# A change to a kernel

A Trainium2 kernel in raw Bass. Each change is traced through the code before it is run; then its result is given, and at the end why.

## The inputs

From the reference program:

~~~python
D_MODEL = 1024
BATCH = 1
SEQ = 512
DEPTH = 1
NSA_HEADS = 8
NSA_KV_HEADS = 2
NSA_HEAD_DIM = 64
NSA_GROUP = NSA_HEADS // NSA_KV_HEADS
NSA_WIDTH = NSA_HEADS * NSA_HEAD_DIM
CMP_BLOCK = 32
CMP_STRIDE = 16
SLC_BLOCK = 64
SLC_TOPK = 16
WINDOW = 512
Q_BLOCK = 128
FORCE_SCORE = 1e4
NEG_INF = -1e30
RWKV_HEADS = 8
RWKV_HEAD_DIM = 64
RWKV_WIDTH = RWKV_HEADS * RWKV_HEAD_DIM
DECAY_RANK = 64
ICLR_RANK = 64
VRES_RANK = 32
GATE_RANK = 128
LNX_EPS = 1e-5 * RWKV_HEAD_DIM
D_FF = 2816
CONV_WIDTH = 3
EPS = 1e-6
NSA_Q_COLS = NSA_WIDTH
NSA_KV_COLS = NSA_KV_HEADS * NSA_HEAD_DIM
NSA_GATE_COLS = NSA_HEADS * 3
RWKV_SPLITS = (RWKV_WIDTH, RWKV_WIDTH, RWKV_WIDTH, DECAY_RANK, ICLR_RANK, GATE_RANK)
RWKV_COLS = sum(RWKV_SPLITS)
MERGE_COLS = 2 * D_MODEL
IN_SPLITS = (NSA_Q_COLS, NSA_KV_COLS, NSA_KV_COLS, NSA_KV_COLS, NSA_KV_COLS, NSA_KV_COLS, NSA_KV_COLS, NSA_GATE_COLS, RWKV_COLS, MERGE_COLS)
IN_COLS = sum(IN_SPLITS)
N_ATT_GROUPS = 3
ATT_HEADS_PER_GROUP = 4
def setup_inputs(seed=0):
    out = dict(first_inputs(seed))
    for name, value in second_inputs(seed + 1).items():
        if name != "x":
            out[name + "_2"] = value
    return out
def setup_inputs(seed=0):
    import zlib
    import numpy as np
    out = dict(_drawn_inputs(seed))
    spreads = {}
    factors = {'qk_gain': 3.752,
     'rwkv_k_k': 14.975,
     'rwkv_ln_b': 3.709,
     'conv_b_2': 8.0,
     'mlstm_i_bias_2': 64.0,
     'ffn2_pre_g_2': 2.734,
     'ffn2_post_g_2': 3.935}
    for name, (base, spread) in spreads.items():
        noise = np.random.default_rng([zlib.crc32(name.encode()), seed]).standard_normal(out[name].shape)
        drawn = base * np.exp(spread * noise) if base else spread * noise
        out[name] = __import__('jax').numpy.asarray(drawn.astype(out[name].dtype))
    for name, factor in factors.items():
        out[name] = (out[name] * factor).astype(out[name].dtype)
    return out
~~~

## The kernel

This version passes the check below. Parts that the changes do not touch are left out, as marked.

~~~python
from contextlib import ExitStack
import numpy as np
import concourse.bass as bass
from concourse import mybir
F32 = mybir.dt.float32
F32R = mybir.dt.float32r
ACT = mybir.ActivationFunctionType
ALU = mybir.AluOpType
AX = mybir.AxisListType
T = 512
D = 1024
KD = D // 128
FF = 2816
KF = FF // 128
# ... lines 15 to 17 left out
NH, NG, DH = 8, 2, 64
NC = 31
A_UNITS = 11
R_TILES = 14
M_TILES = 16
LNX_EPS = 1e-5 * 64
DECAY = float(np.exp(-0.5))
STAGES = [("nsa", A_UNITS), ("rwkv_merge", R_TILES + M_TILES), ("proj", 8), ("out1", 8),
# ... lines 26 to 33 left out
PARAMS = [("norm_mix", 8), ("norm_ffn", 8), ("mu", 14), ("w0", 4), ("a0", 4), ("k_k", 4), ("k_a", 4),
# ... lines 35 to 37 left out
COL = {}
_n = 0
for _name, _count in PARAMS:
    COL[_name] = _n
    _n += _count
NPAR = _n
# ... lines 44 to 50 stand in the diff
        self.at, self.turn, self.per = at, turn, per
        self.slot = at % 2
    def value(self, more=0):
        n = self.at + more
        return n if self.turn is None else self.turn * self.per + n
    def half(self):
        n = self.at // 2
        return n if self.turn is None else self.turn * (self.per // 2) + n
    def __add__(self, n):
        return Index(self.at + n, self.turn, self.per)
def build_program(nc, io):
    ctx = ExitStack()
    def sb(name, shape, dt=F32, scope=ctx):
        return scope.enter_context(nc.sbuf_tensor(name, shape, dt))
    sems = {}
    def sem(name):
        if name not in sems:
            sems[name] = ctx.enter_context(nc.semaphore(name))
        return sems[name]
    with ctx:
# ... lines 71 to 76 left out
        tmp = sb("tmp", [128, 8, T])
        par = sb("par", [128, NPAR])
# ... lines 79 to 81 left out
        sel = sb("sel", [128, 8])
        rst = sb("rst", [128, T])
        eps, lnx_eps = sel[:, 3:4], sel[:, 4:5]
        psum = ctx.enter_context(nc.psum_tensor("psum", [128, 8, 512], F32))
        z1 = ExitStack()
        zm = sb("zm", [128, R_TILES + M_TILES, T + 1], scope=z1)
        masks1 = sb("masks1", [128, 512 + 128 + 128 + 512 + 256], scope=z1)
        causal = masks1[:, 0:512]
# ... lines 90 to 95 stand in the diff
        blocks_flat = blocks[:].rearrange("p c l n -> p (c l n)")
        s_cmp, pt_cmp = blocks_flat[:, 0:1024], blocks_flat[:, 1024:2048]
        s_cmp5 = s_cmp.rearrange("p (b i g n) -> p b i g n", b=TB, i=4, g=NG)
        att_s = [[tmp[:, 4 * par_ + n] for n in range(4)] for par_ in range(2)]
        att_pt = [blocks_flat[:, 512 * n:512 * n + 512] for n in range(4)]
# ... lines 101 to 121 left out
        sq_nsa = [zm[:, 24 + n, 1:] for n in range(6)]
        o_nsa, o_rwkv = x[:, 0:4], x[:, 4:8]
        nsa.close()
        rw = ExitStack()
        a_t = sb("a_t", [128, 4, T], scope=rw)
        dw = sb("dw", [128, 4, T], scope=rw)
        g_t = sb("g_t", [128, 4, T], scope=rw)
        lora = sb("lora", [128, 2, 512], scope=rw)
        tm_all = sb("tm", [128, 4, 3, 128], scope=rw)
        wm2 = sb("wm", [128, 2, 2, 192], scope=rw)
        inv = sb("inv", [128, 2, 2, 64], scope=rw)
        dd = sb("dd", [128, 2, 2, 2, 64], scope=rw)
        de = sb("de", [128, 2, 2, 2, 64], scope=rw)
        gt = sb("gt", [128, 2, 2, 64], scope=rw)
# ... lines 136 to 142 stand in the diff
        z_k = zm[:, 4:8].rearrange("p a t -> p (a t)")
        z_rank = zm[:, 12:14].rearrange("p a t -> p (a t)")
        lora_flat = lora[:].rearrange("p a t -> p (a t)")
        sc = [t.rearrange("p (h n) -> p h n", h=2) for t in (z_k[:, 0:640], z_k[:, 640:1280], z_k[:, 1280:1920],
                                                             z_rank[:, 0:640])]
# ... lines 148 to 150 left out
        rw.close()
# ... lines 152 to 155 left out
        z1.close()
# ... lines 157 to 211 left out
        p2 = psum[:, 2]
# ... lines 213 to 216 left out
        p7 = psum[:, 7]
        ML_AT = ((0, 512), (512, 896), (1024, 1280), (896, 1024))
        ml_s_ps = (psum[:, 5], psum[:, 6, 0:384], psum[:, 7, 0:256], psum[:, 6, 384:512])
        def half(n):
            return slice(64 * n, 64 * n + 64)
        def tok(n):
            return slice(128 * n, 128 * n + 128)
# ... lines 224 to 235 left out
        def col(name, n=0):
            return par[:, bass.ds(COL[name] + n, 1)]
# ... lines 238 to 269 left out
        def _(pool):
# ... lines 271 to 280 left out
            def residual(m, ks):
                for k in ks:
                    pool.wait_ge(sem("post_scaled"), KD * m + k + 1)
                    pool.tensor_tensor(x[:, k], x[:, k], tmp[:, k], ALU.add).then_inc(sem("x_added"), 1)
# ... lines 285 to 293 left out
        def _(pe):
            def mm(out, lhsT, rhs, start=True, stop=True):
                return pe.matmul(out, lhsT, rhs, start=start, stop=stop)
# ... lines 297 to 306 left out
            def open_bank(o):
                if o.at >= 2 or o.turn is not None:
                    pe.wait_ge(sem(f"freed{o.slot}"), o.half())
# ... lines 310 to 325 left out
            def stat_of_acc(a):
                pe.wait_ge(sem("acc_done"), 9 * a + 9)
                mm(p2, ones, acc[:]).then_inc(sem("stat_sum"), 1)
# ... lines 329 to 364 left out
            pe.wait_ge(sem("head_squared"), 1)
# ... lines 366 to 387 left out
            pe.wait_ge(sem("head_root"), 1)
# ... lines 389 to 455 left out
            def loop_part(t, ks):
# ... lines 457 to 459 left out
                if ks[0] == 0:
                    open_unit(w)
                    pe.wait_ge(sem(f"freed{(w + -1).slot}"), (w + -1).half() + 1)
# ... lines 463 to 488 left out
                loop_part(t, range(4, 8))
                nsa_pv(t)
            nsa_back(15)
            pe.wait_ge(sem("nsa_out"), 16)
# ... lines 493 to 503 stand in the diff
                    pe.wait_ge(sem("lora_g_taken"), c - 1)
# ... lines 505 to 521 stand in the diff
                last.then_inc(sem("head_spread"), 1)
            for c in (23, 24, 25):
                merge_unit(c)
            def turn_chunk(n):
                i, c = n // 4, n % 4
                if n:
                    pe.wait_ge(sem("wm_ready"), n)
                for q, src in enumerate((a_t[:, i], tmp[:, 2 * i], dw[:, i], zm[:, 8 + i])):
                    last = pe.transpose(p2[:, tok(q)], src[:, tok(c)], ident[:])
                last.then_inc(sem("tr_done"), 1)
            def chunk_scores(n):
                i = n // 4
                bt, kt, ar = a_t[:, i], dw[:, i], tmp[:, 2 * i:2 * i + 2]
                if n:
                    pe.wait_ge(sem("sc_ready"), n)
                for a, lhs in enumerate((bt, kt)):
# ... lines 538 to 646 left out
            pe.wait_ge(sem("prepared"), 4)
# ... lines 648 to 687 left out
            def pair_sums(i):
# ... lines 689 to 691 left out
                mm((p2, p4)[i % 2], blk64[:], o_rwkv[:, i]).then_inc(sem("y_mean"), 1)
                if i >= 2:
                    pe.wait_ge(sem("bonus_made"), i - 1)
                mm((p3, p5)[i % 2], blk64[:], zm[:, i, 0:T]).then_inc(sem("bonus_mm"), 1)
            def pair_var(i):
                pe.wait_ge(sem("head_squared"), i + 6)
                if i == 2:
                    pe.wait_ge(sem("head_root"), 4)
# ... lines 700 to 768 left out
            for i in range(2):
                for q in range(2):
# ... lines 771 to 773 left out
                    def v_blocks(n):
                        slot = (162 + 11 * hh + 6 + n) % 2
                        pe.wait_ge(sem(f"freed{slot}"), (ou + 6 + n).half() + 1)
# ... lines 777 to 807 left out
                    def att_back(r):
                        pe.wait_ge(sem("att_normed"), 4 * hh + r + 1)
                        pe.wait_ge(sem("att_out"), 4 * hh + r)
                        pe.transpose(p2[:, 0:128], att_on[:], ident[:]).then_inc(sem("att_back"), 1)
# ... lines 812 to 837 left out
            def mlstm_head(i, more):
                gu, ou = Index(238, i, 10), Index(206, i, 10)
                def val_blocks(n):
                    slot = n % 2
                    pe.wait_ge(sem(f"freed{slot}"), (ou + 4 + n).half() + 1)
# ... lines 843 to 909 left out
        def _(act):
            def high_part(g):
                act.wait_ge(sem(f"raw_in{g.slot}"), (g.half() + 1) * 16)
                if g.at >= 2 or g.turn is not None:
                    act.wait_ge(sem("unit_used"), g.value(-1))
                act.activation(w_hi[:, g.slot], raw[:, g.slot], ACT.Copy).then_inc(sem("hi_ready"), 1)
# ... lines 916 to 918 left out
            def stat_root(r):
                act.wait_ge(sem("stat_sum"), r + 1)
                act.activation(p3, p2, ACT.Sqrt, bias=eps, scale=1.0 / D).then_inc(sem("stat_root"), 1)
            def round_x(gains, k):
                act.activation(h_hi[:, k], x[:, k], ACT.Copy, scale=col(gains, k)).then_inc(sem("rounded"), 1)
            def square_x(k):
                act.activation(tmp[:, k], x[:, k], ACT.Square).then_inc(sem("squared"), 1)
# ... lines 926 to 941 left out
            def square_u(n, m):
                act.wait_ge(sem(f"freed{m % 2}"), m // 2 + 1)
                return act.activation(sq_nsa[n], u[:, m], ACT.Square)
            for c in range(3, 10):
                high_part(Index(c))
                if c < 7:
                    last = square_u(c - 3, c - 3)
                    if c == 6:
                        last.then_inc(sem("head_squared"), 1)
# ... lines 951 to 962 left out
            act.activation(rq[:, 0:32], p2[:, 0:32], ACT.Sqrt, bias=eps, scale=1.0 / DH).then_inc(sem("head_root"), 1)
            high_part(Index(11))
            act.wait_ge(sem("cmp_keys"), 1)
            act.activation(k_cmp[:, 1, 0:NC], k_cmp[:, 0, 0:NC], ACT.Square).then_inc(sem("cmp_act"), 1)
            act.wait_ge(sem("key_sum"), 1)
            act.activation(rq[:, 32:48], p7[:, 0:16], ACT.Sqrt, bias=eps, scale=1.0 / DH).then_inc(sem("key_root"), 1)
# ... lines 969 to 972 left out
            high_part(Index(13))
            act.wait_ge(sem("nsa_tm"), 1)
            act.activation(v_win[:, :, :, 0:DH], p4.rearrange("p (b g d) -> p b g d", b=TB, g=NG), ACT.Copy)
            act.activation(gate_tm[:], p2.rearrange("p (b n) -> p b n", b=TB)[:, :, 0:24], ACT.Sigmoid)\
                .then_inc(sem("gates_ready"), 1)
            high_part(Index(14))
# ... lines 979 to 982 left out
            high_part(Index(15))
            act.wait_ge(sem("cmp_mm"), 5)
            act.activation(pt_cmp[:, 0:512], p2, ACT.Copy).then_inc(sem("cmp_pt"), 1)
            def nsa_exp(t):
                i, b = t // 4, t % 4
                for g in range(NG):
                    act.wait_ge(sem("nb_ready"), 2 * t + g + 1)
                    for r in range(2):
                        p = att_s[t % 2][2 * g + r][:, 0:128 * b + 128]
                        at = 8 * i + 2 * b + g
                        last = act.activation(p, p, ACT.Exp, bias=soft_nb[:, t % 2, g, r:r + 1],
                                              scale=q_scale[:, at:at + 1])
                    last.then_inc(sem("exp_done"), 1)
            def slc_copy(t, g):
                n = 128 * (t % 4) + 128
                act.wait_ge(sem("probs_tm"), 2 * t + g + 1)
                if t:
                    act.wait_ge(sem("pv_done"), t)
                act.activation(att_pt[2 * g][:, 0:n], p6[:, 0:n], ACT.Copy).then_inc(sem("pt_slc_ready"), 1)
# ... lines 1002 to 1007 stand in the diff
                slc_copy(t, 0)
                if t:
                    nsa_store(t - 1)
                slc_copy(t, 1)
                if t < 15:
# ... lines 1013 to 1048 stand in the diff
                act.wait_ge(sem("tr_done"), n + 1)
                act.activation(tm[k][:, 0], p2[:, 0:128], ACT.Copy, scale=-1.0)
                act.activation(wm[k][:, :, 0:64], p2[:, 128:256].rearrange("p (h k) -> p h k", h=2), ACT.Copy)
                act.activation(tm[k][:, 1:3].rearrange("p a n -> p (a n)"), p2[:, 256:512], ACT.Copy)\
                    .then_inc(sem("tm_ready"), 1)
            def squares(n, late):
                act.wait_ge(sem("power_mm"), 7 * (n // 2) + (5 if late else 1))
                act.activation(dd[:].rearrange("p c h a n -> p (c h a n)"), p7, ACT.Copy)\
                    .then_inc(sem("power_ready"), 1)
            def part_of_p7(a):
                return p7.rearrange("p (c a n) -> p c a n", c=4, a=2)[:, :, a]
            def fourths(n, late):
                act.wait_ge(sem("power_mm"), 7 * (n // 2) + (6 if late else 2))
                act.activation(de[:, :, :, 0].rearrange("p c h n -> p (c h) n"), part_of_p7(1), ACT.Copy)\
                    .then_inc(sem("power_ready"), 1)
            def near_applied(n):
                act.wait_ge(sem("power_mm"), 7 * (n // 2) + 4)
                act.activation(de[:, :, :, 1].rearrange("p c h n -> p (c h) n"), part_of_p7(0), ACT.Copy)\
                    .then_inc(sem("power_ready"), 1)
                act.wait_ge(sem("inv_ready"), 3 * n + 4)
                for p in range(2):
                    last = act.activation(wm_pair[n // 2 % 2][:, p, :, 0:128],
                                          (p5, p6)[p][:, 0:384].rearrange("p (h n) -> p h n", h=2)[:, :, 0:128], ACT.Copy)
# ... lines 1072 to 1084 left out
            def center_square(i):
                act.wait_ge(sem("yc_made"), i + 1)
                act.activation(tmp[:, 2 * i], o_rwkv[:, i], ACT.Square).then_inc(sem("head_squared"), 1)
            def var_root(i):
                act.wait_ge(sem("head_sum"), (i | 1) + 3)
                act.activation(rs[:, 32 + 8 * i:40 + 8 * i], p7[:, 8 * i:8 * i + 8], ACT.Sqrt, bias=lnx_eps,
                               scale=1.0 / DH).then_inc(sem("head_root"), 1)
# ... lines 1092 to 1104 left out
            for k in range(KD):
                act.activation(h_hi[:, k], x[:, k], ACT.Copy).then_inc(sem("rounded"), 1)
            act.wait_ge(sem("freed0"), 21)
            act.wait_ge(sem("freed1"), 20)
            for n in range(4):
                v = zm[:, R_TILES + 4 * n:R_TILES + 4 * n + 4, 1:]
                act.activation(v, v, ACT.Sigmoid).then_inc(sem("merge_sig"), 1)
            act.wait_ge(sem("h_ready"), 16)
            act.dma_start(x[:], io["x"]).then_inc(sem("x_back"), 16)
            def round_y(yset, stage):
                with act.Fori(0, 4) as i:
                    for c in range(2):
                        wait_apart("merged", 8 * yset + 2 * i + c + 1, "lora_in")
# ... lines 1118 to 1124 left out
            def tile_hi(r, a, gains, o, i, c):
                ob = Index(o + c, i, 2)
                act.wait_ge(sem("acc_done"), 9 * a + 1 + 2 * i + c)
                wait_apart(f"freed{ob.slot}", ob.half() + 1, "x_back")
# ... lines 1129 to 1131 left out
                act.activation(sq[:, ob.slot], xt, ACT.Square).then_inc(sem("squared"), 1)
            def square_f(o, last, i, c):
                ob = Index(o + c, i, 2)
                act.wait_ge(sem("unit_used"), last.value(1))
                act.activation(sq[:, ob.slot], psum[:, ob.slot], ACT.Square).then_inc(sem("squared"), 1)
# ... lines 1137 to 1160 left out
            def ffn_act(f, up, o):
                with act.Fori(0, KF) as i:
                    gb, ub = Index(o, i, 2), Index(o + 1, i, 2)
                    if f == 0:
                        for c in range(2):
                            ob = (gb, ub)[c]
                            wait_apart(f"normed{ob.slot}", Index(c, i, 2).half() + 1, "x_back")
                            act.activation(tmp[:, c], psum[:, ob.slot], ACT.Copy,
                                           scale=col("ffn_conv", 4 * KF + c + 2 * i)).then_inc(sem("scaled"), 1)
                            high_part(Index(FIRST[up] + 2 + c, i, 2))
                            if c == 0:
                                wait_apart(f"freed{ob.slot}", ob.half() + 1, "x_back")
                                act.activation(tmp[:, 2], tmp[:, 0], ACT.Silu).then_inc(sem("silu_done"), 1)
                    else:
                        act.wait_ge(sem(f"freed{gb.slot}"), gb.half() + 1)
# ... lines 1176 to 1179 left out
                    act.activation(tile_of(hid_hi, i), tmp[:, 3], ACT.Copy).then_inc(sem("hid_rounded"), 1)
# ... lines 1181 to 1203 left out
            act.activation(rows[0:4, 1], rows[0:4, 1], ACT.Exp, scale=-1.0).then_inc(sem("row_a"), 1)
            act.wait_ge(sem("row_a"), 2)
            act.activation(rows[0:4, 1], rows[0:4, 1], ACT.Ln, bias=sel[0:4, 2:3]).then_inc(sem("row_a"), 1)
            for i in range(2):
                for q in range(2):
# ... lines 1209 to 1214 left out
                    def att_exp(r):
                        act.wait_ge(sem("att_nb"), 4 * hh + r + 1)
                        act.activation(att_p[:, r % 2], att_p[:, r % 2], ACT.Exp, bias=att_small[:, r % 2, 3:4],
                                       scale=128 ** -0.5).then_inc(sem("att_exp"), 1)
# ... lines 1219 to 1225 left out
                    for r in range(4):
# ... lines 1227 to 1230 left out
                        act.activation(att_pT[:, 0:512], p6, ACT.Copy).then_inc(sem("att_pt_a"), 1)
# ... lines 1232 to 1236 left out
            act.activation(em_row, em_row, ACT.Exp, scale=-1.0).then_inc(sem("row_a"), 1)
            with act.Fori(0, 4) as i:
                gu, ou = Index(238, i, 10), Index(206, i, 10)
                for c in range(8):
                    slot = c % 2
                    if c < 4:
# ... lines 1243 to 1245 left out
                        act.activation(ml_qk[:, c], psum[:, slot], ACT.Identity, bias=col("conv_b", t),
                                       scale=col("conv_w", t + 48)).then_inc(sem("ml_scaled"), 1)
                        act.wait_ge(sem(f"freed{slot}"), (ou + c).half() + 1)
                        act.activation(ml_qk[:, c], ml_qk[:, c], ACT.Silu).then_inc(sem("ml_q_ready"), 1)
                    if c >= 6:
                        act.wait_ge(sem(f"freed{slot}"), (ou + c).half() + 1)
# ... lines 1252 to 1264 left out
                    if c in (5, 6):
                        n = c - 5
                        act.wait_ge(sem("ml_v_done"), 2 * i + n + 1)
                        act.activation(ml_v[:, :, tok(n)], (p2, p3)[n].rearrange("p (b d) -> p b d", b=TB),
                                       ACT.Copy).then_inc(sem("ml_v_ready"), 1)
# ... lines 1270 to 1272 left out
                for b in range(TB):
                    last = act.activation(ml_hn[:, b], psum[:, 2 + b, 0:256], ACT.Square,
                                          scale=ml_small[:, 4 + b:5 + b], accum_out=ml_small[:, 8 + b:9 + b])
# ... lines 1276 to 1282 left out
            for k in range(4):
                act.activation(ah_hi[:, k], att_o[:, k], ACT.Copy).then_inc(sem("att_rounded"), 1)
            act.wait_ge(sem("unit_used"), FIRST["branch"])
            for k in range(KD):
                act.activation(h_hi[:, k], mo[:, k], ACT.Copy).then_inc(sem("rounded"), 1)
            for n in range(4):
                v = gates[:, 4 * n:4 * n + 4]
                act.activation(v, v, ACT.Sigmoid).then_inc(sem("merge_sig"), 1)
            with act.Fori(0, 2) as i:
                for j in range(2):
                    g = Index(FIRST["branch"] + 3 * j + 2, i, 6)
                    high_part(g)
                    for c in range(2):
                        high_part(g + 1 + c)
                        m = 4 * i + 2 * j + c
                        wait_apart("merged", m + 9, "lora_in")
                        act.activation(tile_of(y2_hi, m), tmp[:, 2 * c], ACT.Copy).then_inc(sem("y_rounded"), 1)
            with act.Fori(0, 4) as i:
                for c in range(2):
                    high_part(Index(FIRST["out2"] + 2 + c, i, 2))
# ... lines 1303 to 1310 left out
        def _(dve):
            def take(g, o, dst):
                dve.wait_ge(sem("unit_used"), g.value(1))
                dve.tensor_tensor(dst, psum[:, o.slot], rst[:], ALU.mult).then_inc(sem(f"freed{o.slot}"), 1)
# ... lines 1315 to 1326 left out
            def low_x(nset, gains, k):
                dve.wait_ge(sem("rounded"), 8 * nset + k + 1)
                dve.scalar_tensor_tensor(h_lo[:, k], x[:, k], col(gains, k), h_hi[:, k].bitcast(F32),
                                         ALU.mult, ALU.subtract).then_inc(sem("h_ready"), 1)
            dve.memset(zm[:, 0:R_TILES, 0:1], 0.0).then_inc(sem("zero_col"), 1)
# ... lines 1332 to 1337 stand in the diff
            dve.memset(v_win[:, :, :, DH:DH + 1], 1.0)
            dve.memset(hid_rep[:], 0.0)
            dve.memset(v_cmp[:], 0.0).then_inc(sem("gain_ready"), 1)
            def take_u(c):
                take(Index(c), Index(c), u[:, c])
            def take_zm(c):
                w = Index(A_UNITS + c)
                take(w, w, zm[:, c, 1:])
# ... lines 1346 to 1351 left out
            for c in range(2):
                src = u[:, 4 + c].rearrange("p (n s) -> p s n", s=16)
                for m in range(2):
                    last = dve.tensor_tensor(
                        blocks[:, c, 16 * m:16 * m + 16, 0:NC], src[:, :, m:m + NC],
                        cmp_pe[:, c, 16 * m:16 * m + 16].unsqueeze(2).to_broadcast([128, 16, NC]), ALU.add)
# ... lines 1358 to 1360 left out
            dve.tensor_scalar(gain[:, 0:3], par[:, COL["qk_gain"] + 1:COL["qk_gain"] + 4],
                              par[:, COL["qk_gain"]:COL["qk_gain"] + 1], None, ALU.mult).then_inc(sem("gain_ready"), 1)
            take_u(8)
            dve.wait_ge(sem("head_root"), 1)
# ... lines 1365 to 1416 left out
            dve.tensor_reduce(cmp_r[:], s_by_h, AX.X, ALU.add).then_inc(sem("soft_step"), 1)
# ... lines 1418 to 1420 left out
            dve.tensor_copy(pt_cmp[:, 512:1024], p7).then_inc(sem("cmp_pt"), 1)
# ... lines 1422 to 1434 left out
            def nsa_max(t):
# ... lines 1436 to 1441 left out
                for g in range(NG):
                    for r in range(2):
                        last = dve.tensor_tensor_reduce(out=att_s[t % 2][2 * g + r][:, 0:n],
                                                        in0=psum[:, 2 + 2 * g + r, 0:n],
                                                        in1=causal[:, 384 - 128 * b:512], scale=1.0, scalar=NEG,
                                                        op0=ALU.add, op1=ALU.max,
# ... lines 1448 to 1452 left out
            def win_copy(t, g):
# ... lines 1454 to 1457 left out
                dve.tensor_copy(att_pt[2 * g + 1][:, 0:n], p7[:, 0:n]).then_inc(sem("pt_win_ready"), 1)
            def nsa_mix(t):
# ... lines 1460 to 1466 left out
                for r in range(2):
                    for g in range(NG):
                        o = o_acc[:, b, i, g]
                        last = dve.scalar_tensor_tensor(o, sums[:, g, r, 0:DH], soft_r[:, g, r:r + 1], o,
                                                        ALU.mult, ALU.add)
                    if r == 0:
# ... lines 1473 to 1478 stand in the diff
            cmp_out(2)
            take_zm(3)
            cmp_out(3)
            for t in range(16):
# ... lines 1483 to 1485 left out
                    nsa_max(t + 1)
                if t % 4:
                    w = loop_unit(t)
                    dve.wait_ge(sem("unit_used"), w.value(1))
# ... lines 1490 to 1499 stand in the diff
            dve.memset(keep[:, ::64], 0.0).then_inc(sem("prep"), 1)
            dve.wait_ge(sem("zero_col"), 1)
            dve.wait_ge(sem("freed0"), 14)
            dve.wait_ge(sem("freed1"), 13)
# ... lines 1504 to 1529 stand in the diff
            dve.reciprocal(rs[:, 0:32], rs[:, 0:32]).then_inc(sem("head_rstd"), 1)
            dve.wait_ge(sem("omm_ready"), 1)
            KEYS_AT, PAIR_AT = (4, 7, 12, 17), (10, 15, 20, 22)
            def keys_of(i):
                kh = lora[:, i % 2]
                if i >= 2:
                    dve.wait_ge(sem("prepared"), i - 1)
                dve.tensor_scalar(kh, a_t[:, i], col("k_a", i), omm[:, 14 + i:15 + i], ALU.mult, ALU.add)\
                    .then_inc(sem("prep"), 1)
                dve.wait_ge(sem("decay_ready"), i + 1)
                dve.tensor_tensor(tmp[:, 2 * i + 1], zm[:, i, 0:T], x[:, 4 + i], ALU.mult).then_inc(sem("prep"), 1)
                dve.tensor_copy(l_end[:, i], x[:, 4 + i, 63::64])
                dve.wait_ge(sem("prep"), KEYS_AT[i] + 1)
                dve.tensor_tensor(kh, kh, zm[:, 4 + i, 0:T], ALU.mult).then_inc(sem("prep"), 1)
                dve.wait_ge(sem("prep"), KEYS_AT[i] + 3)
                dve.scalar_tensor_tensor(zm[:, i, 0:T], zm[:, i, 0:T], col("r_k", i), kh, ALU.mult, ALU.mult)
            def pair_ready(i):
# ... lines 1547 to 1549 left out
                dve.wait_ge(sem("kk_normed"), i + 1)
                dve.tensor_tensor(a_t[:, i], a_t[:, i], ar, ALU.mult).then_inc(sem("prep"), 1)
                ac = ar.rearrange("p (c n) -> p c n", c=8)
                lc = x[:, 4 + i].rearrange("p (c n) -> p c n", c=8)
                dve.wait_ge(sem("prep"), PAIR_AT[i] + 1)
                dve.tensor_tensor(a_t[:, i], a_t[:, i], dw[:, i], ALU.mult).then_inc(sem("prep"), 1)
                dve.tensor_tensor(ac[:, :, 1:], ac[:, :, 1:], lc[:, :, 0:63], ALU.mult)
# ... lines 1557 to 1563 stand in the diff
            keys_of(2)
            pair_ready(1)
            take_merge(21)
            keys_of(3)
            pair_ready(2)
            take_merge(22)
            pair_ready(3)
            for c in (23, 24, 25):
                take_merge(c)
# ... lines 1573 to 1581 left out
            def values(n):
                dve.wait_ge(sem("akv_mm"), n + 1)
                dve.tensor_copy(wm[n % 4][:, :, 64:128], p2[:, 0:128].rearrange("p (h v) -> p h v", h=2))\
# ... lines 1585 to 1587 left out
            def first_power(n):
                dve.wait_ge(sem("sc_ready"), n + 2)
                for p in range(2):
                    last = dve.tensor_tensor(inv[:, p], sc[(n + p) % 4][:, :, 0:64], eye, ALU.add)
# ... lines 1592 to 1597 left out
            def near_applied(n):
# ... lines 1599 to 1603 left out
                dve.tensor_tensor(inv[:], de[:, :, :, 1], eyes, ALU.add).then_inc(sem("inv_ready"), 1)
# ... lines 1605 to 1624 left out
            def next_state(m):
                dve.wait_ge(sem("state_mm"), state_count(m))
                dve.scalar_tensor_tensor(st[:, m % 8 + 1], p0[:, 0:64], l_end[:, m // 8, m % 8:m % 8 + 1],
                                         ql[:, m // 2 % 2, m % 2], ALU.mult, ALU.add).then_inc(sem("state_ready"), 1)
            def outer_y(n):
                y = o_rwkv[:, n // 4, 128 * (n % 4):128 * (n % 4) + 256]
                dve.wait_ge(sem("y_mm"), n // 2 + 1)
                dve.tensor_tensor(y, y, p1[:, 0:256], ALU.add).then_inc(sem("y_done"), 1)
# ... lines 1633 to 1677 left out
            def var_inverse(i):
                dve.wait_ge(sem("head_root"), i + 3)
                dve.reciprocal(rs[:, 32 + 8 * i:40 + 8 * i], rs[:, 32 + 8 * i:40 + 8 * i]).then_inc(sem("head_rstd"), 1)
# ... lines 1681 to 1719 left out
            with dve.Fori(0, 4) as i:
                for c in range(2):
                    g = Index(FIRST["proj"] + c, i, 2)
                    dve.wait_ge(sem("unit_used"), g.value(1))
                    dve.tensor_tensor(tmp[:, 2 * c], psum[:, g.slot], tile_of(zm, R_TILES + 2 * i + c)[:, 1:],
                                      ALU.mult).then_inc(sem(f"freed{g.slot}"), 1)
# ... lines 1726 to 1731 left out
            def add_to_x(stage, o, r, a, nset, gains, per_unit=1):
                dve.memset(acc[:], 0.0).then_inc(sem("acc_done"), 1)
                with dve.Fori(0, 4) as i:
                    for c in range(2):
# ... lines 1736 to 1739 left out
                        dve.tensor_tensor(xt, xt, psum[:, ob.slot], ALU.add).then_inc(sem(f"freed{ob.slot}"), 1)
# ... lines 1741 to 1746 left out
                        dve.tensor_tensor(acc[:], acc[:], sq[:, ob.slot], ALU.add).then_inc(sem("acc_done"), 1)
# ... lines 1748 to 1750 left out
            def ffn_dve(f, up, o):
                with dve.Fori(0, KF) as i:
                    gb, ub = Index(o, i, 2), Index(o + 1, i, 2)
                    if f == 0:
                        for c in range(2):
# ... lines 1756 to 1758 left out
                            dve.scalar_tensor_tensor(tmp[:, c, 1:], psum[:, ob.slot, 0:T - 1],
                                                     col("ffn_conv", 2 * KF + c + 2 * i), tmp[:, c, 1:],
                                                     ALU.mult, ALU.add).then_inc(sem("conv_half"), 1)
                            dve.wait_ge(sem("conv_half"), 2 * i + c + 1)
                            dve.scalar_tensor_tensor(tmp[:, c, 2:], psum[:, ob.slot, 0:T - 2],
                                                     col("ffn_conv", c + 2 * i), tmp[:, c, 2:],
                                                     ALU.mult, ALU.add).then_inc(sem(f"freed{ob.slot}"), 1)
                        dve.wait_ge(sem(f"freed{ub.slot}"), ub.half() + 1)
                    else:
                        take(Index(FIRST[up], i, 2), gb, tmp[:, 4])
                        take(Index(FIRST[up] + 1, i, 2), ub, tmp[:, 1])
                        dve.wait_ge(sem(f"freed{ub.slot}"), ub.half() + 1)
# ... lines 1771 to 1777 left out
            def f_tiles(stage, o, r, a, gains, factor, per_unit):
                dve.memset(acc[:], 0.0).then_inc(sem("acc_done"), 1)
                with dve.Fori(0, 4) as i:
                    for c in range(2):
# ... lines 1782 to 1786 left out
                        dve.tensor_tensor(acc[:], acc[:], sq[:, ob.slot], ALU.add).then_inc(sem("acc_done"), 1)
                        dve.tensor_scalar(tile_of(tmp, 2 * i + c), psum[:, ob.slot], col(gains, 2 * i + c), factor,
                                          ALU.mult, ALU.mult).then_inc(sem(f"freed{ob.slot}"), 1)
                rms_rstd(r, p3)
                for c in range(2):
                    ob = Index(o + 6 + c)
                    dve.wait_ge(sem(f"freed{ob.slot}"), ob.half() + 1)
# ... lines 1794 to 1812 left out
            dve.tensor_scalar(rows[0:4, 0], rows[0:4, 1], par_if[0:4, 1:2], None, ALU.add).then_inc(sem("row_v"), 1)
            dve.wait_ge(sem("freed1"), 81)
            dve.tensor_scalar(rows[0:4, 2], rows[0:4, 3], par_if[0:4, 0:1], None, ALU.add).then_inc(sem("row_u"), 1)
# ... lines 1816 to 1826 left out
            def gate_maxima():
# ... lines 1828 to 1830 left out
                dve.tensor_tensor(em_row, b_row, nmu_row, ALU.add).then_inc(sem("row_v"), 1)
# ... lines 1832 to 1835 left out
            dve.tensor_reduce(rope_sign[:], rmat[0:32], AX.X, ALU.add).then_inc(sem("rope_signed"), 1)
# ... lines 1837 to 1841 left out
            for i in range(2):
                for q in range(2):
# ... lines 1844 to 1846 left out
                    def rope_it(c):
                        dve.wait_ge(sem(f"freed{(ou + c).slot}"), (ou + c).half() + 1)
# ... lines 1849 to 1885 left out
                    for c in range(9):
# ... lines 1887 to 1889 left out
                        else:
                            g, o = gu + c, ou + c
                            dve.wait_ge(sem("unit_used"), g.value(1))
                            dve.tensor_tensor(dst.rearrange("p (r m) -> p r m", r=4), by_residue(psum[:, o.slot]),
                                              by_residue(rst[:]), ALU.mult).then_inc(sem(f"freed{o.slot}"), 1)
# ... lines 1895 to 1902 left out
                    for r in range(4):
# ... lines 1904 to 1907 left out
                        dve.tensor_copy(att_pT[:, 512:768], p7[:, 0:256]).then_inc(sem("att_pt_b"), 1)
# ... lines 1909 to 1920 left out
            with dve.Fori(0, 4) as i:
# ... lines 1922 to 1924 left out
                for c in range(4):
# ... lines 1926 to 1929 left out
                    for n in (1, 2, 3):
# ... lines 1931 to 1936 left out
                        else:
                            ins.then_inc(sem(f"freed{slot}"), 1)
# ... lines 1939 to 1985 left out
            with dve.Fori(0, 2) as i:
                for j in range(2):
                    for c in range(2):
# ... lines 1989 to 1992 left out
                        dve.tensor_tensor(tmp[:, 2 * c], psum[:, ob.slot], tile_of(gates, 8 + m), ALU.mult)\
                            .then_inc(sem(f"freed{ob.slot}"), 1)
# ... lines 1995 to 2007 left out
            for k in range(KD):
                post_scale(k)
                if k % 2:
                    dve.wait_ge(sem("post_scaled"), 2 * KD + k + 1)
                    dve.tensor_tensor(x[:, k], x[:, k], tmp[:, k], ALU.add).then_inc(sem("x_final"), 1)
def _shape_constants():
# ... lines 2014 to 2027 left out
    sel = np.zeros((128, 8))
# ... lines 2029 to 2048 left out
def _layout(a):
# ... lines 2050 to 2052 left out
    q, kc, vc, ks, vs, kw, vw, gl, rw, mg = (w[:, at[n]:at[n + 1]] for n in range(10))
# ... lines 2054 to 2062 left out
    par = {"norm_mix": _cols(a["norm_mix"][0]), "norm_ffn": _cols(a["norm_ffn"][0]),
# ... lines 2064 to 2076 left out
    lora = np.stack([np.concatenate([a["rwkv_w_up"][0], a["rwkv_a_up"][0]]), a["rwkv_g_up"][0]], axis=1)
# ... lines 2078 to 2114 left out
    half = 16
# ... lines 2116 to 2134 left out
~~~

## The check

Each version is built for the chip and then run in the instruction-level simulator with its race detector on. The run must end, and the outputs must be finite and agree with the reference within bounds. A version can fail by a data race, a semaphore race, a deadlock, NaN or inf, wrong values, a read of memory that it has not written, or a refusal by the build. The simulator fills memory that was never written with NaN and refuses most reads of bytes that still belong to an earlier tile. The race detector takes semaphore waits and drains, with what follows from them, as order. Queue order serves between TensorE's matmuls and transposes, except in the row-tile case below; on another engine it does not order a compute instruction's write after an earlier compute instruction's read, whatever the distance. It also counts as data races, when nothing orders them, two engines on one PSUM bank and 32-partition quadrant, reads included; two matmuls from different row tiles of one tiling mode into one bank and quadrant; and two Pool instructions in which different Q7 cores both read or both write the same 16 partitions, the cores being counted from each operand's start partition. A wait on an engine's compute instruction covers its earlier compute instructions. Most reads of SBUF or PSUM bytes last written under another tensor's name are refused, padding included.

## Change 1, to the kernel above

~~~diff
--- before.py
+++ after.py
@@ -44,7 +44,6 @@
 SWAP = [(n + 16) % 32 for n in range(32)]
 ROW_UNIT = 44
 assert FIRST["mix"] % 2 == 1 and ROW_UNIT % 2 == 0
-MIX_ORDER = (12, 13, 4, 5, 6, 7, 0, 1, 2, 3, 8, 9, 10, 11)
 class Index:
     def __init__(self, at, turn=None, per=0):
         assert per % 2 == 0
@@ -90,6 +89,8 @@
         cmp_add = masks1[:, 512:640].rearrange("p (b n) -> p b n", b=TB)
         cmp_mul = masks1[:, 640:768].rearrange("p (b n) -> p b n", b=TB)
         kinds = masks1[:, 768:1536].rearrange("p (a n) -> p a n", a=6)
+        omm = sb("omm", [128, 20], scope=z1)
+        mix_part = [zm[:, 28 + n, 0:T] for n in range(2)]
         nsa = ExitStack()
         u = sb("u", [128, A_UNITS, T], scope=nsa)
         blocks = sb("blocks", [128, 2, 32, NC + 1], scope=nsa)
@@ -136,7 +137,6 @@
         pt = sb("pt", [128, 2, 2, 64], scope=rw)
         ql = sb("ql", [128, 2, 2, 64], scope=rw)
         st = sb("st", [128, 8, 64], scope=rw)
-        omm = sb("omm", [128, 20], scope=rw)
         rs = sb("rs", [128, 64], scope=rw)
         l_end = sb("l_end", [128, 4, 8], scope=rw)
         keep = causal
@@ -493,11 +493,7 @@
             def merge_unit(c):
                 w = Index(A_UNITS + c)
                 unit(w, w, h_hi, h_lo)
-            merge_unit(16)
-            merge_unit(17)
-            pe.wait_ge(sem("lora_in"), 16)
-            pe.wait_ge(sem("rank_ready"), 1)
-            for c in range(4):
+            def lora_up(c):
                 bank_w, bank_a, bank_g = ((p2, p3, p4), (p5, p6, p7))[c % 2]
                 if c >= 2:
                     pe.wait_ge(sem("lora_taken"), c - 1)
@@ -505,17 +501,27 @@
                 mm(bank_w, lora[0:64, 0, tok(c)], zm[0:64, 12, 0:T])
                 mm(bank_a, lora[64:128, 0, tok(c)], zm[64:128, 12, 0:T])
                 mm(bank_g, lora[:, 1, tok(c)], zm[:, 13, 0:T]).then_inc(sem("lora_done"), 1)
-            merge_unit(18)
-            pe.wait_ge(sem("lora_taken"), 4)
-            pe.wait_ge(sem("lora_g_taken"), 4)
+            merge_unit(16)
+            pe.wait_ge(sem("lora_in"), 16)
+            pe.wait_ge(sem("rank_ready"), 1)
+            lora_up(0)
             for i in range(4):
                 pe.wait_ge(sem("head_squared"), i + 2)
                 for b in range(TB):
-                    last = mm(p2[:, 8 * i + 2 * b:8 * i + 2 * b + 2], tmp[:, 2 * i + 1, tok(b)], sel[:, 0:2])
+                    last = mm(p7[:, 8 * i + 2 * b:8 * i + 2 * b + 2], tmp[:, 2 * i + 1, tok(b)], sel[:, 0:2])
             last.then_inc(sem("head_sum"), 1)
+            merge_unit(17)
+            pe.wait_ge(sem("head_root"), 2)
+            lora_up(1)
+            lora_up(2)
+            merge_unit(18)
+            lora_up(3)
             for i in range(4):
                 merge_unit(19 + i)
                 pe.wait_ge(sem("head_rstd"), 2)
+                if i == 0:
+                    pe.wait_ge(sem("lora_taken"), 3)
+                    pe.wait_ge(sem("lora_g_taken"), 3)
                 if i >= 2:
                     pe.wait_ge(sem("kk_normed"), i - 1)
                 last = spread_heads((p3, p4)[i % 2], rs, 8 * i)
@@ -1002,6 +1008,15 @@
             def nsa_store(t):
                 act.wait_ge(sem("nsa_tm"), t + 2)
                 act.activation(o_nsa[:, t // 4, tok(t % 4)], p1[:, 260:388], ACT.Copy).then_inc(sem("nsa_out"), 1)
+            def scale_part(n):
+                w = Index(A_UNITS + n)
+                act.wait_ge(sem(f"freed{w.slot}"), w.half() + 1)
+                if n >= 2:
+                    act.wait_ge(sem("mixed"), n - 1)
+                if n == 0:
+                    act.wait_ge(sem("omm_ready"), 1)
+                act.activation(mix_part[n % 2], zm[:, n, 1:], ACT.Copy, scale=omm[:, n:n + 1])\
+                    .then_inc(sem("pre_mixed"), 1)
             nsa_exp(0)
             high_part(Index(16))
             for t in range(16):
@@ -1013,36 +1028,40 @@
                     nsa_exp(t + 1)
                 if t % 4:
                     high_part(loop_unit(t) + 2)
+                if 1 <= t <= R_TILES:
+                    scale_part(t - 1)
             nsa_store(15)
-            act.wait_ge(sem("omm_ready"), 1)
             act.wait_ge(sem("pt_slc_ready"), 32)
             act.dma_start(lora[:], io["lora"]).then_inc(sem("lora_in"), 16)
-            for m, n in enumerate(MIX_ORDER):
-                if m >= 8:
-                    act.wait_ge(sem("mixed"), m - 7)
-                act.activation(tmp[:, m % 8], zm[:, n, 1:], ACT.Copy, scale=omm[:, n:n + 1])\
-                    .then_inc(sem("pre_mixed"), 1)
-                if m == 3:
-                    act.wait_ge(sem("mixed"), 2)
-                    act.activation(zm[0:64, 12, 0:T], zm[0:64, 12, 0:T], ACT.Tanh)
-                    act.activation(zm[:, 13, 0:T], zm[:, 13, 0:T], ACT.Sigmoid).then_inc(sem("rank_ready"), 1)
-                if m in (9, 13):
-                    high_part(Index(A_UNITS + 18 + m // 13))
-            for c in range(4):
+            act.wait_ge(sem("mixed"), R_TILES)
+            act.activation(zm[0:64, 12, 0:T], zm[0:64, 12, 0:T], ACT.Tanh)
+            act.activation(zm[:, 13, 0:T], zm[:, 13, 0:T], ACT.Sigmoid).then_inc(sem("rank_ready"), 1)
+            for i in range(4):
+                act.wait_ge(sem("kk_made"), i + 1)
+                act.activation(tmp[:, 2 * i + 1], tmp[:, 2 * i], ACT.Square).then_inc(sem("head_squared"), 1)
+            def lora_take(c):
                 bank_w, bank_a = ((p2, p3), (p5, p6))[c % 2]
                 act.wait_ge(sem("lora_done"), c + 1)
                 act.activation(dw[:, c], bank_w, ACT.Sigmoid, bias=col("w0", c))
                 act.activation(a_t[:, c], bank_a, ACT.Sigmoid, bias=col("a0", c)).then_inc(sem("lora_taken"), 1)
-            for i in range(4):
-                act.wait_ge(sem("kk_made"), i + 1)
-                act.activation(tmp[:, 2 * i + 1], tmp[:, 2 * i], ACT.Square).then_inc(sem("head_squared"), 1)
-            for i in range(4):
+            def decay(i):
                 act.wait_ge(sem("decay_sum"), i + 1)
                 act.activation(dw[:, i], x[:, 4 + i], ACT.Exp, scale=DECAY)
                 act.activation(x[:, 4 + i], x[:, 4 + i], ACT.Exp, scale=-DECAY).then_inc(sem("decay_ready"), 1)
+            high_part(Index(A_UNITS + 18))
+            lora_take(0)
             act.wait_ge(sem("head_sum"), 2)
-            act.activation(rs[:, 0:32], p2[:, 0:32], ACT.Sqrt).then_inc(sem("head_root"), 1)
-            for c in range(20, 28):
+            act.activation(rs[:, 0:32], p7[:, 0:32], ACT.Sqrt).then_inc(sem("head_root"), 1)
+            decay(0)
+            high_part(Index(A_UNITS + 19))
+            lora_take(1)
+            lora_take(2)
+            decay(1)
+            decay(2)
+            high_part(Index(A_UNITS + 20))
+            lora_take(3)
+            decay(3)
+            for c in range(21, 28):
                 high_part(Index(A_UNITS + c))
             def turned(n):
                 k = n % 4
@@ -1332,6 +1351,9 @@
             dve.wait_ge(sem("par_in"), 32)
             for k in range(KD):
                 low_x(0, "norm_mix", k)
+            dve.tensor_scalar(omm[:, 0:14], par[:, COL["mu"]:COL["mu"] + 14], -1.0, 1.0, ALU.mult, ALU.add)
+            dve.tensor_scalar(omm[:, 14:18], par[:, COL["k_a"]:COL["k_a"] + 4], -1.0, 1.0, ALU.mult, ALU.add)\
+                .then_inc(sem("omm_ready"), 1)
             rms_rstd(0)
             take(Index(0), Index(0), u[:, 0])
             dve.memset(v_slc[:, :, :, DH:DH + 1], 1.0)
@@ -1473,6 +1495,10 @@
                         last.then_inc(sem("soft_step"), 1)
                         dve.wait_ge(sem("soft_step"), mix_step(t, 3))
                 last.then_inc(sem("nsa_mixed"), 1)
+            def mix_previous(n):
+                dve.wait_ge(sem("pre_mixed"), n + 1)
+                dve.scalar_tensor_tensor(zm[:, n, 0:T], zm[:, n, 0:T], col("mu", n), mix_part[n % 2],
+                                         ALU.mult, ALU.add).then_inc(sem("mixed"), 1)
             nsa_max(0)
             cmp_out(0)
             cmp_out(1)
@@ -1490,10 +1516,9 @@
                     dve.tensor_tensor(zm[:, w.at - A_UNITS, 1:], p0, rst[:], ALU.mult)\
                         .then_inc(sem(f"freed{w.slot}"), 1)
                 nsa_mix(t)
+                if 1 <= t <= R_TILES:
+                    mix_previous(t - 1)
             dve.wait_ge(sem("nsa_out"), 16)
-            dve.tensor_scalar(omm[:, 0:14], par[:, COL["mu"]:COL["mu"] + 14], -1.0, 1.0, ALU.mult, ALU.add)
-            dve.tensor_scalar(omm[:, 14:18], par[:, COL["k_a"]:COL["k_a"] + 4], -1.0, 1.0, ALU.mult, ALU.add)\
-                .then_inc(sem("omm_ready"), 1)
             dve.tensor_copy(kinds[64:128, :, 0:64], kinds[64:128, :, 64:128]).then_inc(sem("prep"), 1)
             dve.memset(keep, 1.0).then_inc(sem("prep"), 1)
             dve.wait_ge(sem("prep"), 2)
@@ -1504,26 +1529,21 @@
             def take_merge(c):
                 w = Index(A_UNITS + c)
                 take(w, w, zm[:, c, 1:])
-            for m, n in enumerate(MIX_ORDER):
-                dve.wait_ge(sem("pre_mixed"), m + 1)
-                dve.scalar_tensor_tensor(zm[:, n, 0:T], zm[:, n, 0:T], col("mu", n), tmp[:, m % 8],
-                                         ALU.mult, ALU.add).then_inc(sem("mixed"), 1)
-                if m == 8:
-                    take_merge(16)
             dve.wait_ge(sem("mixed"), R_TILES)
             for i in range(4):
                 dve.tensor_scalar(tmp[:, 2 * i], zm[:, 4 + i, 0:T], col("k_k", i), None, ALU.mult)\
                     .then_inc(sem("kk_made"), 1)
-            take_merge(17)
-            for c in range(4):
+            def gate_take(c):
                 dve.wait_ge(sem("lora_done"), c + 1)
                 dve.tensor_copy(g_t[:, c], (p4, p7)[c % 2]).then_inc(sem("lora_g_taken"), 1)
-            dve.wait_ge(sem("prep"), 3)
-            for i in range(4):
+            def decay_scan(i):
                 dve.wait_ge(sem("lora_taken"), i + 1)
                 dve.tensor_tensor_scan(x[:, 4 + i], keep, dw[:, i], 0.0, ALU.mult, ALU.add)\
                     .then_inc(sem("decay_sum"), 1)
-            take_merge(18)
+            dve.wait_ge(sem("prep"), 3)
+            take_merge(16)
+            gate_take(0)
+            decay_scan(0)
             dve.wait_ge(sem("head_root"), 2)
             dve.tensor_scalar(rs[:, 0:32], rs[:, 0:32], 1e-12, None, ALU.max).then_inc(sem("prep"), 1)
             dve.wait_ge(sem("prep"), 4)
@@ -1557,7 +1577,14 @@
                 dve.wait_ge(sem("prep"), PAIR_AT[i] + 2)
                 dve.tensor_tensor(dw[:, i], dw[:, i], lora[:, i % 2], ALU.mult).then_inc(sem("prepared"), 1)
             keys_of(0)
+            take_merge(17)
+            for c in (1, 2):
+                gate_take(c)
+                decay_scan(c)
             keys_of(1)
+            take_merge(18)
+            gate_take(3)
+            decay_scan(3)
             take_merge(19)
             pair_ready(0)
             take_merge(20)
~~~

### Trace

1. The diff, hunk by hunk.
 - `MIX_ORDER` is removed.
 - `omm` moves from scope `rw` to `z1`. `mix_part` is new: `zm[:, 28]` and `zm[:, 29]`, columns 0:T.
 - PE: `lora_up(c)` becomes a function, spread between merge units 16, 17 and 18. Head sums move from p2 to p7. The waits for `lora_taken` 4 and `lora_g_taken` 4 give way to `head_root` 2 and to counts of 3 at i == 0.
 - ACT: `scale_part(n)` runs inside the NSA loop at t = n+1. After the loop come tanh and sigmoid, the squares, then `lora_take` and `decay` interleaved with high parts 18 to 20.
 - DVE: `omm` is written early. `mix_previous(n)` runs inside the loop. `gate_take` and `decay_scan` are interleaved with `take_merge` and `keys_of`.

2. Are the `omm` bytes ready for ACT? DVE writes them after `dve.wait_ge(sem("par_in"), 32)`, and the second instruction increments `omm_ready`. ACT waits for it at n == 0, and DVE waits again before `keys_of`. In `z1` the bytes no longer overlap the NSA tensors, so the early write is safe. The move adds 80 bytes per partition while NSA is live; the total cannot be formed from the printed lines.

3. Does `mix_part` collide with `sq_nsa`, which is `zm[:, 24 + n, 1:]` for n 0 to 5? Tiles 28 and 29 are `sq_nsa[4]` and `sq_nsa[5]`. ACT waits for `head_sum` or `key_sum` from PE before its square roots, well before the loop. The matmuls that read those two tiles are left out, so which of the two sums covers them is not printed. Nothing printed shows a later reader.

4. `scale_part` and `mix_previous` by hand.
 - The 12 loop units are tiles 4 to 15 at the t not divisible by 4: t=1 gives tile 4, t=5 gives 7, t=13 gives 13.
 - At t=1, n=0, unit 11 is slot 1, and the wait is `freed1` ≥ 6. At t=5, n=4, unit 15 asks for `freed1` ≥ 8; tile 4 was taken at t=1. At t=14, n=13, unit 24 asks for `freed0` ≥ 13; tile 13 was taken at t=13.
 - The two-slot reuse waits for `mixed` ≥ n-1, which is the mix of n-2.
 - DVE waits for `pre_mixed` n+1 before overwriting `zm[:, n, 0:T]`, so ACT's read is finished. The zero column and the take precede the `freed` increment that ACT waited for, so that chain orders both for DVE.
 - At t, ACT's remaining work needs `nsa_max(t+1)`, which DVE issues before `mix_previous(t-1)`, and PE's unit, which does not need that mix. No cycle appears.

5. The removed ACT wait on `omm_ready` used to stand before `act.dma_start(lora[:], ...)`. Is `lora`, which lies over NSA memory, still safe to load? `nsa_store(15)` waits for `nsa_tm` 17, the last PE result of the loop, and `pt_slc_ready` 32 covers ACT's own exponentials. The body of `nsa_back` is left out, but it must follow the last `nsa_mixed`, since it transposes that result. No fault is established here.

6. `tmp` is now written by DVE (`kk_made`) after `nsa_out` 16, so the loop's reads of `att_s` are over. `mixed` reaches 14 after t=14, which meets both `R_TILES` waits. ACT's tanh and sigmoid follow the same count.

7. Banks. `lora_up(0)` uses p2, p3, p4; the head sums use p7; `lora_up(1)` reuses p5, p6, p7 only after `head_root` 2, which ACT increments on reading p7. `lora_up(2)` waits for counts of 1 and `lora_up(3)` for counts of 2. `spread_heads` into p3 and p4 waits for 3 and 3, covering chunk 2. The later `prepared` 4 is incremented by DVE after `gate_take(3)` and after `lora_taken` 4, so chunk 3 in p5 to p7 is covered at that point.

8. Progress after the loop.
 - PE merge 16 is unit 27 in slot 1 and needs `freed1` 13, which holds.
 - High part 29 waits for `unit_used` 28, 30 for 29, and 31 for 30.
 - DVE's `take_merge(16)` lets merge 18 open p1, and `take_merge(17)` lets merge 19 open p0.
 - ACT's `decay(0)` follows DVE's `decay_scan(0)`, which needs `lora_taken` 1. Each awaited increment is issued earlier on its own engine's path, so no deadlock shows.

9. The moved `keys_of` and its scratch. The unchanged body reads `kh = lora[:, i % 2]`, then `dve.tensor_scalar(kh, a_t[:, i], ...)`. So `keys_of(0)` writes all 128 partitions and 512 columns of `lora[:, 0]`, and `keys_of(1)` those of `lora[:, 1]`. The same tensor holds the up-projection weights: `mm(bank_w, lora[0:64, 0, tok(c)], ...)`, `mm(bank_a, lora[64:128, 0, tok(c)], ...)`, `mm(bank_g, lora[:, 1, tok(c)], ...)`. Are the weights dead by then?
 - Before the change, DVE waited for `lora_done` 1 to 4 in its gate copies ahead of `keys_of(0)`. That order made the reuse legal.
 - Now the waits ahead of `keys_of(0)` are `lora_done` 1, `lora_taken` 1, `head_root` 2, `prep` 4 and `omm_ready` 1. None covers `lora_up(1)`, `(2)` or `(3)`.
 - For i=0 the guard `if i >= 2` is skipped, so nothing stands before the first write.

10. Could another chain order them, in either direction?
 - `head_root` 2 rests on `head_sum` 2, which PE issues before `lora_up(1)`. It covers only `lora_up(0)` and the head sums.
 - PE waits for the same `head_root` 2 before `lora_up(1)`, so both engines are released by one event. DVE then does the maximum and the reciprocal, and writes `lora[:, 0]` while PE reads columns 128:256 of it.
 - `lora_up(2)` waits for `lora_taken` 1 and `lora_g_taken` 1, and `lora_up(3)` for 2 and 2. PE never waits for the `prep` of `keys_of(0)` ahead of `lora_up(1)`.
 - The Trainium skill's overview says engines run in parallel and are synchronized only through semaphores. Neither the read before the write nor the reverse is ordered. This is a write against a read in SBUF, on bytes `lora[:, 0, 128:512]`.

11. The second half behaves likewise. `keys_of(1)` writes `lora[:, 1]` after `gate_take(2)`, that is after `lora_done` 3. `lora_up(3)` reads `lora[:, 1, 384:512]` after `lora_taken` 2 and `lora_g_taken` 2, with no wait on that write, and `gate_take(3)` comes only afterwards. That is another unordered pair. `lora_up(3)` comes after merge unit 18 on PE, so it would often multiply by overwritten weights: decay, rate and gate values for the last channels would be wrong too.

12. Weighing. The in-loop mixing, the bank moves and the progress order hold on the printed lines. The reuse of `lora` as `kh` does not: the unordered pair exists on every schedule, because no semaphore relates the two. Wrong values would follow from the same overlap, but the race detector is expected to meet it first, at `keys_of(0)` against `lora_up(1)` to `lora_up(3)`. The forecast is a data race on `lora`.

Verdict before the run: it fails with a data race (chance of passing: 3 in 100).

### Result

The version failed with a data race.

~~~text
RaceCondition: Single-core race (core 0)
READ(lora) without proper synchronization with prior op WRITE(lora) which is DVE instruction #396, but this READ is only synchronized with DVE instructions through #387.
Prior Instruction I-11240 : DVE TensorTensor wait:S[prep]>=5 out=[dt.float32@lora_set:[[1024, 128], [1, 512]]] in=[dt.float32@lora_set:[[1024, 128], [1, 512]], dt.float32@zm_set+2052:[[15390, 128], [1, 512]]] op=AluOpType.mult  update:S[prep]++1
Current Instruction I-1987 :  PE Matmult wait:S[head_root]>=2 out=[dt.float32@psum_set+2560:[[4096, 128], [1, 512]]] in=[dt.float32@zm_set+6156:[[15390, 64], [1, 512]], dt.float32@lora_set+128:[[1024, 64], [1, 128]]] start_tensor_calc=True stop_tensor_calc=True tile_size=(64, 128) tile_position=(0, 0) 
~~~

## Trying a fix

Steps 9 to 11 found this fault. DVE instruction #396 is the product into `lora[:, 0]` in `keys_of(0)`. The PE read at `lora+128` is `lora_up(1)`, synchronized only through #387. Both `keys_of` calls must follow `lora_done` 4, hence `gate_take(3)`.

~~~diff
--- before.py
+++ after.py
@@ -1577,13 +1577,13 @@
                 dve.wait_ge(sem("prep"), PAIR_AT[i] + 2)
                 dve.tensor_tensor(dw[:, i], dw[:, i], lora[:, i % 2], ALU.mult).then_inc(sem("prepared"), 1)
-            keys_of(0)
             take_merge(17)
             for c in (1, 2):
                 gate_take(c)
                 decay_scan(c)
-            keys_of(1)
             take_merge(18)
             gate_take(3)
             decay_scan(3)
+            keys_of(0)
+            keys_of(1)
             take_merge(19)
             pair_ready(0)
~~~

`gate_take(3)` waits for `lora_done` 4, so every weight read precedes the first `kh` write. The `prep` counts stay: neither gate copies nor scans increment it. `lora_up(3)` needs only `gate_take(1)`, `lora_take(1)` and merge 18, whose bank `take_merge(16)` frees, so no wait cycle appears. The chief risk is a later fault the first one hid, perhaps in left-out scores or banks; it weighs modestly. Chance of passing: 85 in 100.

The patched version passed the check.

The pass bears out the cause and this order in the simulator; the patched version was not run on a chip. The patch cures the fault, giving up the overlap of `keys_of(0)` and `keys_of(1)` with the later chunks. By the printed waits both calls could stand before `decay_scan(3)`. The forecast's "`lora_up(3)` needs only" is false: PE reaches it after `head_root` 2 and `lora_up(2)` too.

## Why change 1 failed

The rule, from the check, is that accesses by two engines to the same SBUF bytes, at least one of them a write, must be ordered by semaphore waits or drains, or by what follows from them. Before the change, the waits in the four gate copies ahead of `keys_of(0)` supplied that order.

A chip would be harmed too. The Trainium skill's architecture page has engines run in parallel, joined only by semaphores. `lora_up(3)` even waits for `lora_g_taken` 2, which `gate_take(1)` raises after `keys_of(0)`, so it must read overwritten weights (not run on a chip).

The trace in hindsight. Steps 9 and 10 decided it, with the right pair.

Step 9: "the waits ahead of `keys_of(0)` are" five is incomplete: `mixed` 14, `prep` 3 and `unit_used` 28 (`take_merge(16)`), among others, also precede it; none covers `lora_up(1)`.

Step 10: "Neither the read before the write nor the reverse is ordered", given for columns 128:512, holds only for 128:384. `lora_up(3)` waits for `lora_g_taken` 2, behind `keys_of(0)`, so columns 384:512 are read after the write.

Step 12: "no semaphore relates the two" fails likewise for `lora_up(3)`. Step 11: "often" is always for plane 0.

Step 11's second pair on `lora[:, 1]` is real and is ordered in the patched version. That pass also settles steps 2, 3 and 5 in the simulator, which rested on left-out lines. For step 8 it shows progress in the patched order only.

To carry over. When a block of consumers is split and interleaved with later work, list which of its waits also released a reused buffer, and check that every remaining reader is done before the later work writes that buffer.
